# A change to a kernel

A Trainium2 kernel in raw Bass. Each change is traced through the code before it is run; then its result is given, and at the end why.

## The inputs

From the reference program:

~~~python
D_MODEL = 1024
BATCH = 1
SEQ = 256
DEPTH = 2
N_META = 16
Q_BLOCK = 128
ROPE_THETA = 500000.0
RMS_EPS = 1e-6
MLA_HEADS = 8
MLA_NOPE = 64
MLA_ROPE = 32
MLA_V = 64
MLA_Q_RANK = 384
MLA_KV_RANK = 256
DIFF_HEADS = 4
DIFF_DH = 64
DIFF_ROPE = DIFF_DH // 4
D_FF = -(-(8 * D_MODEL) // (3 * 256)) * 256
COL_Q_LAT = MLA_Q_RANK
COL_KV_LAT = MLA_KV_RANK
COL_K_ROPE = MLA_ROPE
COL_DIFF_Q = DIFF_HEADS * 2 * DIFF_DH
COL_DIFF_K = DIFF_HEADS * 2 * DIFF_DH
COL_DIFF_V = DIFF_HEADS * 2 * DIFF_DH
COL_GATE_A = D_MODEL
COL_GATE_B = D_MODEL
IN_COLS = COL_Q_LAT + COL_KV_LAT + COL_K_ROPE + COL_DIFF_Q + COL_DIFF_K + COL_DIFF_V + COL_GATE_A + COL_GATE_B
kernel_name = "hybrid_mla_diffattn_gated_block"
_drawn_inputs = setup_inputs
def setup_inputs(seed: int = 0) -> dict:
    key = jax.random.key(seed)
    ks = jax.random.split(key, 20)
    f32 = jnp.float32
    def w(k, shape, fan_in):
        return jax.random.normal(k, shape, f32) * (fan_in ** -0.5)
    def gain(k, shape):
        return 1.0 + 0.02 * jax.random.normal(k, shape, f32)
    return {
        "x": jax.random.normal(ks[0], (BATCH, SEQ, D_MODEL), f32),
        "meta_tokens": jax.random.normal(ks[1], (N_META, D_MODEL), f32),
        "norm_mix_pre": gain(ks[2], (DEPTH, D_MODEL)),
        "norm_mix_post": gain(ks[3], (DEPTH, D_MODEL)),
        "norm_ffn_pre": gain(ks[4], (DEPTH, D_MODEL)),
        "norm_ffn_post": gain(ks[5], (DEPTH, D_MODEL)),
        "w_in": w(ks[6], (DEPTH, D_MODEL, IN_COLS), D_MODEL),
        "mla_q_norm": gain(ks[7], (DEPTH, MLA_Q_RANK)),
        "mla_kv_norm": gain(ks[8], (DEPTH, MLA_KV_RANK)),
        "mla_w_uq": w(ks[9], (DEPTH, MLA_Q_RANK, MLA_HEADS * (MLA_NOPE + MLA_ROPE)), MLA_Q_RANK),
        "mla_w_ukv": w(ks[10], (DEPTH, MLA_KV_RANK, MLA_HEADS * (MLA_NOPE + MLA_V)), MLA_KV_RANK),
        "w_o_mla": w(ks[11], (DEPTH, MLA_HEADS * MLA_V, D_MODEL), MLA_HEADS * MLA_V),
        "diff_lambda": 0.1 * jax.random.normal(ks[12], (DEPTH, 4, DIFF_DH), f32),
        "diff_subln": gain(ks[13], (DEPTH, 2 * DIFF_DH)),
        "w_o_diff": w(ks[14], (DEPTH, DIFF_HEADS * 2 * DIFF_DH, D_MODEL), DIFF_HEADS * 2 * DIFF_DH),
        "w_out": w(ks[15], (DEPTH, D_MODEL, D_MODEL), D_MODEL),
        "w_gate_up": w(ks[16], (DEPTH, D_MODEL, 2 * D_FF), D_MODEL),
        "w_down": w(ks[17], (DEPTH, D_FF, D_MODEL), D_FF),
    }
def setup_inputs(seed=0):
    import zlib
    import numpy as np
    out = dict(_drawn_inputs(seed))
    spreads = {}
    factors = {'norm_ffn_post': 3.379,
     'mla_q_norm': 8.0,
     'mla_kv_norm': 7.302,
     'diff_lambda': 8.0,
     'diff_subln': 7.788}
    for name, (base, spread) in spreads.items():
        noise = np.random.default_rng([zlib.crc32(name.encode()), seed]).standard_normal(out[name].shape)
        drawn = base * np.exp(spread * noise) if base else spread * noise
        out[name] = __import__('jax').numpy.asarray(drawn.astype(out[name].dtype))
    for name, factor in factors.items():
        out[name] = (out[name] * factor).astype(out[name].dtype)
    return out
~~~

## The kernel

This version passes the check below. Parts that the changes do not touch are left out, as marked.

~~~python
import concourse.bass as bass
from concourse import mybir
from contextlib import ExitStack
import math
import numpy as np
P = 128
D_MODEL, SEQ, DEPTH, N_META = 1024, 256, 2, 16
TOK = SEQ + N_META
MLA_HEADS, NOPE, ROPE, MLA_V = 8, 64, 32, 64
Q_RANK, KV_RANK = 384, 256
DIFF_HEADS, DIFF_DH = 4, 64
DIFF_ROPE = DIFF_DH // 4
D_FF = -(-(8 * D_MODEL) // (3 * 256)) * 256
THETA, EPS = 500000.0, 1e-6
MLA_SCALE = 1.0 / math.sqrt(NOPE + ROPE)
DIFF_SCALE = 1.0 / math.sqrt(DIFF_DH)
LAM_INIT = [0.8 - 0.6 * math.exp(-0.3 * l) for l in range(DEPTH)]
MASKED = -1e30
KC = D_MODEL // P
QC, KVC = Q_RANK // P, KV_RANK // P
FC = D_FF // P
HW = NOPE + ROPE
DOWN_SPLIT = (6, 6, 5, 5)
HALF = D_MODEL // 2
TAIL = 8
SLOT = 8 * P
RING, RAW, AHEAD, BANKS = 8, 4, 6, 4
EXTRA = 2
HI_AHEAD = AHEAD + 1
CH = [(0, 16), (16, 144), (144, 272)]
KEYS = [(0, 128), (128, 256), (256, 272)]
B0, B1, A0, A1 = 0, 272, 272, 416
HEAD_SUMS = 448
E_COLS = A0 + 2 * P
T_A0, T_B0, T_A1, T_B1, T_B2 = 0, 128, 256, 272, 400
# ... lines 36 to 43 stand in the diff
PRE_MIX, NQ, NKV, NDIFF, POST_MIX, PRE_FFN, POST_FFN = range(NORMS)
PE_ADDS = {POST_MIX, POST_FFN, NORMS + POST_MIX, NORMS + POST_FFN}
LAST_NORM = NORMS * DEPTH - 1
CHUNKS = {PRE_MIX: KC, NQ: QC, NKV: KVC, POST_MIX: KC, PRE_FFN: KC, POST_FFN: KC}
ENDS = {"lat": [1] * 6, "dq": [1] * 4, "dk": [1] * 4, "dv": [1] * 4, "uq": [2, 2, 2], "ukv": [4, 4],
        "gate": [1] * 16, "oa": [2] * 4, "ob": [2] * 4, "out": [1] * 8, "gu": [1] * (2 * FC),
        "down": [0, 0, 0, 1] * KC}
TURNS = [("uq", 0), ("dv", 0), ("uq", 1), ("dv", 1), ("uq", 2), ("dv", 2), ("ukv", 0), ("dv", 3), ("ukv", 1)]
O_DQ = Q_RANK + KV_RANK + ROPE
O_DK = O_DQ + DIFF_HEADS * 2 * DIFF_DH
O_DV = O_DK + DIFF_HEADS * 2 * DIFF_DH
O_G = O_DV + DIFF_HEADS * 2 * DIFF_DH
G_MIXPRE, G_MIXPOST, G_FFNPRE, G_FFNPOST, G_Q, G_KV, G_SUB = 0, 8, 16, 24, 32, 35, 37
GAINS = 38
GAIN_COLS = 80
FIRST = 4
X_PARTS = [(0, 1), (1, 2), (2, 4), (4, 6), (6, 8)]
X_OF = [0, 1, 2, 2, 3, 3, 4, 4]
PIECES = [(0, 1), (1, 2), (2, 3), (3, 4), (4, 6), (6, 8)]
C_ID, C_MASK, C_MASKM, C_COSD, C_SIND, C_COSM, C_SINM = 0, 128, 256, 512, 784, 1056, 1328
C_ALL = 1600
def ends_of(l, name):
    return [1] * (FC - TAIL) + [0] * TAIL if name == "down" and l == DEPTH - 1 else ENDS[name]
class Plan:
    def __init__(self):
        self.slot, self.tile, self.name_of = {}, {}, []
        self.slot_done, self.tile_done = [], []
        done = 0
        for l in range(DEPTH):
            order = [(n, i) for n in ("lat", "dq", "dk") for i in range(len(ends_of(l, n)))] + TURNS
            order += [(n, i) for n in ("gate", "oa", "ob", "out", "gu", "down") for i in range(len(ends_of(l, n)))]
            for name, i in order:
# ... lines 76 to 90 left out
        self.bank, self.before = [], []
        last = {}
        for t, (l, name) in enumerate(self.name_of):
# ... lines 94 to 96 left out
            else:
                wide = name in ("lat", "dq", "dk", "uq", "dv") or name == "ukv" and i < MLA_HEADS // 2
# ... lines 99 to 117 left out
def build_trunk(nc: bass.Bass, xT, x_rows, first_weights, weights, lam_in, consts, gain_rows, out):
# ... lines 119 to 122 left out
    with ctx:
# ... lines 124 to 149 left out
        (q_t, dqk, v_tok, gates), at = place(att0, [
            ("q_t", [P, MLA_HEADS, TOK], f32), ("dqk_t", [P, 8, TOK], f32),
            ("v_tok", [P, 3, 1024], f32), ("gates", [P, 16, TOK], f32)])
        gates_last_at = at - 4 * TOK
        k_t = nc.alloc_sbuf_tensor_at("k_t", [P, MLA_HEADS, TOK], f32, offset=base + 4 * ((RAW + 2 * RING) * SLOT + GAIN_COLS + 3 * KC * TOK))
        lat_at = at
        (lat_hi, lat_lo), at = place(lat_at, [("lat_hi", [P, QC + KVC, TOK], f32r), ("lat_lo", [P, QC + KVC, TOK], f32r)])
        (e_t, pt, ptm), _ = place(lat_at, [("e_t", [P, 2, E_COLS], f32), ("pt", [P, 2, N_META + PT_COLS], f32), ("ptm", [P, UNITS, 16], f32)])
        assert _ <= at
        v_at = at
        (kv_t, dv_t), at = place(v_at, [("kv_t", [P, MLA_HEADS, TOK], f32), ("dv_t", [P, DIFF_HEADS, TOK], f32)])
        (am_hi, am_lo, od), _ = place(v_at, [("am_hi", [P, 4, TOK], f32r), ("am_lo", [P, 4, TOK], f32r),
                                             ("od", [P, DIFF_HEADS, TOK], f32)])
# ... lines 163 to 171 left out
        dqk_at = att0 + 4 * MLA_HEADS * TOK
# ... lines 173 to 203 left out
        ps = [ctx.enter_context(nc.psum_tensor(f"bank{i}", [P, 512], f32)) for i in range(8)]
# ... lines 205 to 228 left out
        pt_ready, pt_copied, pv_ready, out_hi, out_copied = (sem(n) for n in ("pt_ready", "pt_copied", "pv_ready", "out_hi", "out_copied"))
        eps_ready = sem("eps_ready")
        od_squared, od_ready, od_hi_ready, od_lo_ready = sem("od_squared"), sem("od_ready"), sem("od_hi_ready"), sem("od_lo_ready")
# ... lines 232 to 244 left out
        def emptied(engine, t, more=0):
            by, count = plan.emptied[t]
            engine.wait_ge(act_free if by == "act" else tile_free, count + more)
        def T0(l):
            return 0 if l < DEPTH - 1 else N_META
        def boundary_from(b):
            return N_META if b >= 2 * DEPTH - 1 else 0
        @block.sync
        def _(sp):
# ... lines 254 to 271 left out
            sp.dma_start(x_tok[0:N_META, 0, :], x_rows[0:N_META, 0:D_MODEL]).then_inc(rows_in, 16)
# ... lines 273 to 301 left out
        def _(act):
            def split(n, i=None, per=0):
# ... lines 304 to 309 left out
                if i is None and n in key_rotary_slots:
                    raw, pair = key_rotary_weights(n)
                    act.activation(pair[:, :, 0:ROPE], raw, ACT.Copy).then_inc(hi_ready, 1)
                    return
                act.activation(w_hi[:, n % RING, :], w_raw[:, n % RAW, :], ACT.Copy).then_inc(hi_ready, 1)
# ... lines 315 to 325 left out
            def latent_root(K, bank, width, t0):
# ... lines 327 to 330 left out
                for c in range(n):
                    mm = act.activation(std[K % 2][:, c:c + 1], ps[bank][:, c:c + 1], ACT.Sqrt, bias=eps_h[:, c + 3 - n:c + 4 - n], scale=1.0 / width)
                mm.then_inc(norm_std, 1)
# ... lines 334 to 336 left out
            def latent(l, i):
# ... lines 338 to 340 left out
                if l and i == 0:
                    act.wait_ge(pt_ready, UNITS * l)
                square(K, i if i < QC else i - QC, ps[bank_of(t)][:, c0:TOK], c0)
                act.activation(lat_hi[:, i, c0:], ps[bank_of(t)][:, c0:TOK], ACT.Copy,
                               scale=gain[:, l, G_Q + i:G_Q + i + 1]).then_inc(lat_ready_hi, 1)
            def root(K, bank, width, t0, heads=1, col=0):
# ... lines 347 to 350 left out
                act.activation(std[K % 2][:, 0:n], ps[bank][:, col:col + n], ACT.Sqrt, bias=eps, scale=1.0 / width).then_inc(norm_std, 1)
            def boundary(b, K, g, l):
                t0 = boundary_from(b)
                for c in range(KC):
                    act.wait_ge(r_ready, KC * (b - 1) + c + 1)
                    act.activation(hh[:, c, t0:], r[:, c, t0:], ACT.Copy, scale=gain[:, l, g + c:g + c + 1]).then_inc(h_hi, 1)
# ... lines 357 to 362 left out
            def first_hi(*chunks):
                for c in chunks:
                    act.wait_ge(x_in[X_OF[c]], 16)
                    act.activation(hh[:, c, :], r[:, c, :], ACT.Copy, scale=gain[:, 0, G_MIXPRE + c:G_MIXPRE + c + 1]).then_inc(h_hi, 1)
            def piece_split(i):
                act.wait_ge(piece_in[i], 16)
                a, b = PIECES[i]
                ins = act.activation(w_hi[:, 0:FIRST, a * P:b * P], piece_of(w_first, a, b), ACT.Copy)
# ... lines 371 to 400 left out
            for l in range(DEPTH):
                t0, K0 = T0(l), NORMS * l
                S = lambda name, i=0: plan.slot[l, name, i]
                TL = lambda name, i=0: plan.tile[l, name, i]
                for i in range(6):
# ... lines 406 to 409 left out
                    if i == (5 if l else 3):
                        act.wait_ge(pe_done, plan.tile_done[TL("lat") + 5])
                        act.activation(kr_low, ps[bank_of(TL("lat") + 5)][ROPE:2 * ROPE, 0:TOK], ACT.Copy).then_inc(kr_copied, 1)
# ... lines 413 to 420 left out
                act.activation(k_t[64:96, :, :], krope[64:96, None, :].to_broadcast([32, MLA_HEADS, TOK]), ACT.Copy).then_inc(kr_ready, 1)
                for n in range(S("dq") + 4, S("dk") + 4):
                    split(n + HI_AHEAD)
                for st, i in TURNS:
                    split(S(st, i) + HI_AHEAD)
                    if st == "uq" and i >= 1:
                        for j in (2 * i, 2 * i + 1):
                            t, h = TL("uq", j), 2 * j - 4
                            act.wait_ge(pe_done, plan.tile_done[t])
                            act.activation(q_t[0:NOPE, h, t0:], ps[bank_of(t)][0:NOPE, t0:TOK], ACT.Copy)
                            act.activation(q_t[0:NOPE, h + 1, t0:], ps[bank_of(t)][NOPE:, t0:TOK], ACT.Copy).then_inc(act_free, 1)
                    if st == "ukv":
                        for h in range(4 * i, 4 * i + 4):
                            emptied(act, TL("ukv", h))
                            act.activation(k_t[0:64, h, :], kv_t[0:64, h, :], ACT.Copy).then_inc(k_copied, 1)
                def v_evac(g):
                    act.wait_ge(v_ready, 3 * l + g + 1)
                    if g == 0:
                        act.wait_ge(v_padded, l + 1)
                    for c, (a, b) in enumerate(KEYS):
                        n = b - a
                        if g == 0:
                            act.activation(v_tok[0:n, c, 0:512], ps[4 + c][0:n, :], ACT.Copy).then_inc(v_copied, 1)
                        else:
                            act.activation(v_tok[0:n, c, 512 + 256 * (g - 1):768 + 256 * (g - 1)], ps[4 + c][0:n, 0:256], ACT.Copy).then_inc(v_copied, 1)
                def exps(u):
                    maps = [(4, 0, 0), (5, 1, 2)] if u < DIFF_HEADS else [(4 + u % 2, u % 2, 0)]
                    for m, (bank, e, s) in enumerate(maps):
                        act.wait_ge(negmax_ready, MAPS * l + first_map(u) + m + 1)
                        for part, (a, b) in enumerate(((B0, B1), (A0, A1))):
                            scale = DIFF_SCALE if u < DIFF_HEADS else pscale[:, part:part + 1]
                            last = act.activation(e_t[:, e, a:b], ps[bank][:, a:b], ACT.Exp, bias=mx[u % 2][:, s + part:s + part + 1],
# ... lines 453 to 464 stand in the diff
                    act.activation(pt[:, b, N_META:], ps[6][:, 0:PT_COLS], ACT.Copy).then_inc(pt_copied, 1)
                for i in range(16):
                    u = i - 4
                    if u < 0:
                        split(S("gate") + i + HI_AHEAD)
                        if i < 3:
                            v_evac(i)
                            if i == 1:
                                act.wait_ge(rope_done, 4 * (l + 1))
                                for q in range(4):
                                    act.activation(q_t[64:96, q::4, t0:], q_rot[32 * q:32 * q + 32, :, t0:], ACT.Copy).then_inc(q_placed, 1)
                            if i == 1 and l == 0:
                                act.wait_ge(lam_ready, 1)
                                act.activation(lam_e, lamp, ACT.Exp).then_inc(lam_exp, 1)
                        elif l == 0:
                            act.wait_ge(meta_shift, 1)
                            act.activation(pm[:, 1, 0:128], pm[:, 0, 0:128], ACT.Exp, scale=pscale[0:16, 2:3])
                            act.activation(pm[:, 1, 128:256], pm[:, 0, 128:256], ACT.Exp, scale=DIFF_SCALE).then_inc(meta_exp, 1)
                        continue
                    exps(u)
                    if u >= 1:
                        hi_out(u - 1)
                    split(S("gate") + i + HI_AHEAD)
                    if u == 0 and l == 0:
                        act.wait_ge(meta_pt, 1)
                        act.wait_ge(probs_padded, 1)
                        act.activation(ptm[0:16, :, :], ps[7][0:16, 256:256 + 16 * UNITS].rearrange("p (a b) -> p a b", a=UNITS), ACT.Copy).then_inc(meta_copied, 1)
                    if u == UNITS - 1:
# ... lines 493 to 499 stand in the diff
                for q in range(4):
                    emptied(act, TL("gate") + 4 * q + 3)
                    act.activation(gates[:, 4 * q:4 * q + 4, t0:], gates[:, 4 * q:4 * q + 4, t0:], ACT.Sigmoid).then_inc(sig_ready, 1)
                    if q % 2:
                        split(S("oa") + q // 2 + HI_AHEAD)
                for i in range(2, 4):
                    split(S("oa") + i + HI_AHEAD)
                    for d in range(2 * i - 4, 2 * i - 2):
                        act.wait_ge(od_ready, DIFF_HEADS * l + d + 1)
                        act.activation(od_hi[:, d, t0:], od[:, d, t0:], ACT.Copy, scale=gsub[:, l:l + 1]).then_inc(od_hi_ready, 1)
                def square_tile(K, t, m):
                    if m == KC - 2:
                        act.activation(idle_act, eps, ACT.Sqrt)
                    if m < KC - 1:
                        emptied(act, t)
                        square(K, m, y[:, m, t0:], t0)
                    else:
                        act.wait_ge(pe_done, plan.tile_done[t])
                        square(K, m, ps[bank_of(t)][:, t0:TOK], t0)
                def mix_split(m):
                    act.wait_ge(mix_ready, KC * l + m + 1)
                    act.activation(hh[:, m, t0:], gates[:, 8 + m, t0:], ACT.Copy).then_inc(mix_hi, 1)
                for i in range(4):
                    split(S("ob") + i + HI_AHEAD)
                    mix_split(2 * i)
                    mix_split(2 * i + 1)
                for m in range(KC):
                    split(S("out") + m + HI_AHEAD)
                    square_tile(K0 + POST_MIX, TL("out") + m, m)
                root(K0 + POST_MIX, 7, D_MODEL, t0)
                boundary(2 * l + 1, K0 + PRE_FFN, G_FFNPRE, l)
# ... lines 531 to 545 left out
                def hi_ff(j, i=None):
# ... lines 547 to 550 left out
                    act.activation(dst, src, ACT.Copy).then_inc(ff_hi_ready, 1)
# ... lines 552 to 567 left out
            for q in range(4):
                c, n = q // 2, q % 2
                act.activation(r_tok[:, c, n * HALF:(n + 1) * HALF], ps[4 + q][:, :], ACT.Copy).then_inc(r_tok_ready, 1)
# ... lines 571 to 583 left out
        def _(pool):
# ... lines 585 to 593 left out
                else:
                    pool.wait_ge(rope_done, 4 * l + i)
                pool.wait_ge(rope_in, 4 * l + i + 1)
                pool.tensor_tensor(dst, dst, src, ALU.add).then_inc(rope_done, 1)
            def constants_cast():
                pool.wait_ge(id_in, 16)
                pool.wait_ge(mask_in, 16)
                pool.wait_ge(pe_done, plan.tile_done[0])
                pool.tensor_copy(identb[:, :], ident)
                pool.tensor_copy(maskb[:, :], stage[:, 0, 0:P])
                pool.tensor_copy(maskmb[:, 0:128], stage[0:16, 0, 128:256])
                pool.tensor_copy(maskmb[:, 128:256], stage[0:16, 1, 0:128]).then_inc(const_ready, 1)
            for l in range(DEPTH):
                t0, K0 = T0(l), NORMS * l
                sum_squares(K0 + NQ, t0)
                sum_squares(K0 + NKV, 0)
                if l == 0:
                    constants_cast()
                    pool.wait_ge(const_ready, 2)
                rope_add(l, 0, krope[64:96, :], b_t[64:96, 0, :])
                pool.wait_ge(rope_done, 4 * l + 1)
                pool.memset(v_tok[:, 2, :], 0.0).then_inc(v_padded, 1)
                pool.wait_ge(v_padded, l + 1)
                rope_add(l, 1, dqk[:, 0:4, t0:], rot["dq"][:, :, t0:])
                pool.wait_ge(pe_done, plan.tile_done[plan.tile[l, "ukv", MLA_HEADS - 1]])
                rope_add(l, 2, dqk[:, 4:8, :], rot["dk"])
                rope_add(l, 3, q_rot[:, :, t0:], rot["uq"][:, :, t0:])
                pool.wait_ge(rope_done, 4 * (l + 1))
                if l == 0:
                    pool.memset(ptm[:, :, :], 0.0)
                pool.memset(e_t[:, :, A1:E_COLS], 0.0).then_inc(probs_padded, 1)
                if l == 0:
# ... lines 626 to 632 stand in the diff
                    pool.tensor_tensor(gates[:, 8 + m, t0:], gates[:, 8 + m, t0:], gates[:, m, t0:], ALU.add).then_inc(mix_ready, 1)
                sum_squares(K0 + POST_MIX, t0)
                sum_squares(K0 + PRE_FFN, t0)
                def product(j, i=None):
                    o = 0 if i is None else RING * i
                    p = 0 if i is None else 4 * i
                    J = FC * l + j
                    pool.wait_ge(silu_done, J + 1 + p)
                    emptied(pool, plan.tile[l, "gu", 0] + 2 * j + 1, o)
                    if J >= 2:
                        pool.wait_ge(ff_lo_ready, J - 1 + p)
                    pool.tensor_tensor(pbuf[:, j % 2, t0:], sbuf_[:, j % 2, t0:], ubuf[:, j % 2, t0:], ALU.mult).then_inc(ff_prod, 1)
                product(0)
                product(1)
                with pool.Fori(0, 5) as i:
                    for j in range(2, 6):
                        product(j, i)
                if l < DEPTH - 1:
                    sum_squares(K0 + POST_FFN, t0)
                    sum_squares(K0 + NORMS + PRE_MIX, 0)
        @block.vector
        def _(dve):
            steps = [0]
            def step(ins):
                steps[0] += 1
                ins.then_inc(dve_step, 1)
                return steps[0]
            def after(v):
                dve.wait_ge(dve_step, v)
            def split(n, i=None, per=0):
                if n >= plan.slots:
                    return
# ... lines 665 to 688 left out
            def residual(b, K, gp, lp, t0):
                parts, made = (tres, rstd_q), {}
                def product(c):
                    if c >= 2:
                        dve.wait_ge(r_ready, KC * (b - 1) + c - 1)
                    ins = dve.scalar_tensor_tensor(out=parts[c % 2][:, t0:], in0=y[:, c, t0:], scalar=gain[:, lp, gp + c:gp + c + 1],
# ... lines 695 to 699 left out
                def add(c):
# ... lines 701 to 704 left out
                    dve.tensor_tensor(r[:, c, t0:], r[:, c, t0:], parts[c % 2][:, t0:], ALU.add).then_inc(r_ready, 1)
# ... lines 706 to 756 left out
            def lambda_sums():
                dve.wait_ge(lam_loaded, 16)
                emptied(dve, plan.tile[0, "ukv", MLA_HEADS - 1])
# ... lines 760 to 772 left out
            for l in range(DEPTH):
                t0, K0 = T0(l), NORMS * l
                S = lambda name, i=0: plan.slot[l, name, i]
                TL = lambda name, i=0: plan.tile[l, name, i]
# ... lines 777 to 804 left out
                def query_scales(K, n):
                    dve.wait_ge(norm_rec, K + 1)
                    col = rec[K % 2]
                    step(dve.tensor_scalar(pscale[:, 0:1], col[:, n - 1:n], MLA_SCALE, None, ALU.mult))
                    v = step(dve.tensor_scalar(pscale[:, 1:2], col[:, n - 2:n - 1], MLA_SCALE, None, ALU.mult))
                    if n == 3:
                        dve.tensor_scalar(pscale[:, 2:3], col[:, 0:1], MLA_SCALE, None, ALU.mult)
# ... lines 812 to 839 left out
                for st, i in TURNS:
# ... lines 841 to 848 left out
                    elif st == "ukv":
# ... lines 850 to 853 left out
                    elif i == 0:
# ... lines 855 to 861 left out
                def unit_maps(u):
                    return [(4, 0, 0), (5, 1, 2)] if u < DIFF_HEADS else [(4 + u % 2, u % 2, 0)]
                def negmax(u):
                    U = UNITS * l + u
                    if U >= 2:
                        dve.wait_ge(probs_ready, U - 1)
                    for m, (bank, e, s) in enumerate(unit_maps(u)):
                        dve.wait_ge(scores_ready, MAPS * l + first_map(u) + m + 1)
                        dve.reduce_max(mx[u % 2][:, s:s + 1], ps[bank][:, B0:B1], AX.X)
                        v = step(dve.reduce_max(mx[u % 2][:, s + 1:s + 2], ps[bank][:, A0:A1], AX.X))
                        after(v)
                        if u < DIFF_HEADS:
                            dve.tensor_scalar(mx[u % 2][:, s:s + 2], mx[u % 2][:, s:s + 2], -DIFF_SCALE, None, ALU.mult).then_inc(negmax_ready, 1)
                        else:
                            dve.tensor_tensor(mx[u % 2][:, s:s + 2], mx[u % 2][:, s:s + 2], nscale, ALU.mult).then_inc(negmax_ready, 1)
                def probs(u):
                    M = MAPS * l + first_map(u)
                    s = sm[u % 2]
                    e = unit_maps(u)[0][1]
                    dve.wait_ge(exp_ready, M + 1)
                    v = step(dve.reciprocal(s[:, 0:2], s[:, 0:2]))
                    after(v)
                    step(dve.tensor_scalar(e_t[:, e, B0:B1], e_t[:, e, B0:B1], s[:, 0:1], None, ALU.mult))
                    ins = dve.tensor_scalar(e_t[:, e, A0:A1], e_t[:, e, A0:A1], s[:, 1:2], None, ALU.mult)
                    if u >= DIFF_HEADS:
                        ins.then_inc(probs_ready, 1)
                        return
                    step(ins)
                    dve.wait_ge(exp_ready, M + 2)
                    v = step(dve.reciprocal(s[:, 2:4], s[:, 2:4]))
                    after(v)
                    v = step(dve.tensor_scalar(s[:, 2:4], s[:, 2:4], neglam[:, l:l + 1], None, ALU.mult))
                    after(v)
                    for part, (a, b), done in ((1, (A0, A1), probs_first), (0, (B0, B1), probs_ready)):
                        dve.scalar_tensor_tensor(out=e_t[:, 0, a:b], in0=e_t[:, 1, a:b], scalar=s[:, 2 + part:3 + part],
# ... lines 897 to 909 stand in the diff
                    if u < 0:
                        split(S("gate") + i + AHEAD)
                        if i == 0 and l == 0:
                            lambda_sums()
                        if i == 2 and l == 0:
                            lambdas()
                        if i == 3 and l == 0:
                            m3 = lambda a: a.rearrange("p (a b) -> p a b", a=16)
                            dve.wait_ge(meta_scores, 1)
                            v = step(dve.reduce_max(mxm, m3(ps[7][0:16, 0:256]), AX.X))
                            after(v)
                            dve.tensor_tensor(m3(pm[:, 0, :]), m3(ps[7][0:16, 0:256]), mxm[:, :, None].to_broadcast([16, 16, 16]),
                                              ALU.subtract).then_inc(meta_shift, 1)
                            dve.wait_ge(meta_exp, 1)
                            v = step(dve.reduce_sum(mxm, m3(pm[:, 1, :]), AX.X))
                            after(v)
                            v = step(dve.reciprocal(mxm, mxm))
                            after(v)
                            v = step(dve.tensor_scalar(mxm[:, 12:16], mxm[:, 12:16], neglam[0:16, 0:1], None, ALU.mult))
                            after(v)
                            v = step(dve.tensor_tensor(m3(pm[:, 2, :]), m3(pm[:, 1, :]), mxm[:, :, None].to_broadcast([16, 16, 16]), ALU.mult))
                            after(v)
                            dve.tensor_tensor(pm[:, 2, 128:192], pm[:, 2, 128:192], pm[:, 2, 192:256], ALU.add).then_inc(meta_probs, 1)
                        if i == 3:
                            negmax(0)
                        gate(i)
                        continue
                    if u:
                        negmax(u)
                    probs(u)
                    if u >= 1:
                        out_part(u - 1)
                    split(S("gate") + i + AHEAD)
                    gate(i)
                out_part(UNITS - 1)
                K = K0 + NDIFF
                recip(K, t0, DIFF_HEADS)
                for m in range(KC):
# ... lines 948 to 950 left out
                    if m == 2:
                        dve.wait_ge(norm_bc, K + 1)
                        for d in range(DIFF_HEADS):
                            dve.tensor_tensor(od[:, d, t0:], ps[4 + d][:, 64 + t0:64 + TOK], od[:, d, t0:], ALU.mult).then_inc(od_ready, 1)
                    if m in (4, 5):
                        for d in (2 * m - 8, 2 * m - 7):
                            dve.wait_ge(od_hi_ready, DIFF_HEADS * l + d + 1)
# ... lines 958 to 1048 left out
        def _(pe):
            def slot_ready(n, i=None):
                pe.wait_ge(lo_ready, n + 1 + (0 if i is None else RING * i))
            def bank_free(t, i=None, per=0):
                if i is not None:
                    emptied(pe, t - BANKS, per * i)
                elif plan.before[t] is not None:
# ... lines 1056 to 1062 left out
            def tile(t, n, at, width, src, t0, i=None, per=0, inside=None):
                bank_free(t, i, per)
                for k, (a, b) in enumerate(src):
                    if inside and k in inside:
                        inside[k]()
                    mm = block(t, n, at + k * width, width, a, b, t0, k == 0, k == len(src) - 1, ahead=0 if i is None else per)
                mm.then_inc(pe_done, 1)
            def first_tiles(tiles, ready):
# ... lines 1071 to 1074 left out
                def low(k):
                    pe.wait_ge(lo_sem, base + k + 1)
                    for t, n, src, t0 in tiles:
                        mm = pe.matmul(ps[bank_of(t)][:, t0:TOK], w_hi[:, n % RING, k * P:(k + 1) * P], src[k][1],
                                       start=False, stop=k == KC - 1)
                        if k == KC - 1:
                            mm.then_inc(pe_done, 1)
# ... lines 1082 to 1090 left out
            def start_tiles(src):
                for i, (a, b) in enumerate(PIECES):
# ... lines 1093 to 1108 left out
                    for k in range(a, b):
                        for t in range(FIRST):
                            mm = pe.matmul(ps[t][:, :TOK], w_lo[:, t, k * P:(k + 1) * P], src[k][0], start=False, stop=k == KC - 1)
                            if k == KC - 1:
                                mm.then_inc(pe_done, 1)
            def key_rotary_tile(t, n, src):
                bank_free(t)
                pe.matmul(ps[bank_of(t)][0:2 * ROPE, 0:TOK], w_hi[:, n % RING, 0:2 * ROPE], src[0][0], start=True, stop=False)
                for k, (x_hi, x_lo) in enumerate(src):
                    at = 2 * ROPE * k
                    pe.matmul(ps[bank_of(t)][0:ROPE, 0:TOK], w_hi[:, n % RING, at:at + ROPE], x_lo, start=False, stop=False)
                    if k:
                        mm = pe.matmul(ps[bank_of(t)][0:2 * ROPE, 0:TOK], w_hi[:, n % RING, at:at + 2 * ROPE], x_hi, start=False, stop=k == KC - 1)
                mm.then_inc(pe_done, 1)
            def first_spread():
                pe.wait_ge(id_in, 16)
                pe.wait_ge(norm_rec, 1)
                for c, (a, _) in enumerate(CH):
                    mm = pe.transpose(ps[7][:, 64 + a:64 + a + P], rec[0][:, c:c + 1].to_broadcast([P, P]), ident)
                mm.then_inc(norm_bc, 1)
            def sums(a, bank, col, srcs, count=True, last_ready=None):
                chunks = token_chunks(a)
                for s, src in enumerate(srcs):
                    if s:
                        last_ready()
                    for c, (t_a, _) in enumerate(chunks):
                        last = s == len(srcs) - 1 and c == len(chunks) - 1
                        mm = pe.matmul(ps[bank][:, col + c:col + c + 1], src[:, t_a:t_a + P], ones, start=s == 0 and c == 0, stop=last)
                if count:
                    mm.then_inc(norm_sum, 1)
            def norm_sums(K, bank, t0):
# ... lines 1140 to 1144 left out
                parts = [acc[:, K % 2, :]] + ([sq[:, plan.sq_place[K, CHUNKS[k] - 1], :]] if K in PE_ADDS else [])
                sums(t0, bank, 0, parts, last_ready=lambda: pe.wait_ge(sq_ready, plan.sq0[K] + CHUNKS[k]))
            def spread(K, bank, t0, col=0, count=True):
                for c, (a, _) in enumerate(token_chunks(t0)):
                    mm = pe.transpose(ps[bank][:, 64 + a:64 + a + P], rec[K % 2][:, col + c:col + c + 1].to_broadcast([P, P]), ident)
                if count:
                    mm.then_inc(norm_bc, int(count))
# ... lines 1152 to 1164 left out
            for l in range(DEPTH):
                t0, K0 = T0(l), NORMS * l
                S = lambda name, i=0: plan.slot[l, name, i]
                TL = lambda name, i=0: plan.tile[l, name, i]
# ... lines 1169 to 1197 left out
                for st, i in TURNS:
# ... lines 1199 to 1202 left out
                    elif st == "uq":
# ... lines 1204 to 1208 left out
                def v_transposes(g):
# ... lines 1210 to 1217 left out
                    for c, (a, b) in enumerate(KEYS):
                        for s in range(4):
                            if g == 0:
                                mm = pe.transpose(ps[4 + c][0:b - a, s * P:(s + 1) * P], dv_t[:, s, a:b], ident)
                            else:
                                mm = pe.transpose(ps[4 + c][0:b - a, s * MLA_V:(s + 1) * MLA_V], kv_t[NOPE:, 4 * (g - 1) + s, a:b], ident[NOPE:, NOPE:])
                    mm.then_inc(v_ready, 1)
                def qk(u, a, b):
                    if u < DIFF_HEADS:
                        return [(dqk[o:o + 64, u, a:b], dqk[o:o + 64, 4 + u, :]) for o in (0, 64)]
                    h = u - DIFF_HEADS
                    return [(q_t[0:96, h, a:b], k_t[0:96, h, :])]
                def keys_ready():
# ... lines 1231 to 1233 left out
                    pe.wait_ge(k_copied, MLA_HEADS * (l + 1))
                def meta_rows():
# ... lines 1236 to 1238 left out
                    for m, (q, k) in enumerate(maps):
                        mm = pe.matmul(ps[7][0:16, 16 * m:16 * m + 16], q, k[:, 0:16], start=False, stop=m == 15)
                        if m == 11:
                            mm.then_inc(meta_half, 1)
                            pe.wait_ge(meta_half, 1)
                    mm.then_inc(meta_scores, 1)
                def meta_transposes():
                    pe.wait_ge(meta_probs, 1)
                    for u in range(UNITS):
                        m = 8 + u if u < DIFF_HEADS else u - DIFF_HEADS
                        mm = pe.matmul(ps[7][0:16, 256 + 16 * u:272 + 16 * u], pm[:, 2, 16 * m:16 * m + 16], ident[0:16, 0:16],
                                       start=True, stop=True)
                    mm.then_inc(meta_pt, 1)
                def scores(u):
                    U = UNITS * l + u
                    if U:
                        pe.wait_ge(exp_ready, MAPS * l + first_map(u))
                    banks = (ps[4], ps[5]) if u < DIFF_HEADS else (ps[4 + u % 2],)
                    for bank, (q_b, k) in zip(banks, qk(u, 144, 272)):
                        pe.matmul(bank[:, B0:B1], q_b, k, start=True, stop=False)
                    for bank, (q_a, k) in zip(banks, qk(u, 16, 144)):
                        pe.matmul(bank[:, A0:A1], q_a, k[:, 0:144], start=False, stop=False)
                    for bank in banks:
                        diagonals = bank[:, 144:432].rearrange("p (a b) -> p a b", a=2)[:, :, 0:P]
                        pe.matmul(diagonals, identb[:, :], maskb[:, None, :].to_broadcast([P, 2, P]), start=False, stop=True).then_inc(scores_ready, 1)
                def head_sums(d):
                    pe.wait_ge(od_squared, l + 1)
                    sums(t0, 6, HEAD_SUMS + len(token_chunks(t0)) * d, [b_t[:, d, :]], d == DIFF_HEADS - 1)
                def first_scores():
                    pe.wait_ge(v_copied, 9 * (l + 1))
                    scores(0)
                def transposes(u):
                    if u < DIFF_HEADS:
                        pe.wait_ge(probs_first, DIFF_HEADS * l + u + 1)
                    else:
                        pe.wait_ge(probs_ready, UNITS * l + u + 1)
                    if u == 0:
                        pe.wait_ge(probs_padded, l + 1)
                    e = e_t[:, 0 if u < DIFF_HEADS else u % 2, :]
                    for end, src in ((T_A1 + 16, A0 + P), (T_A0 + P, A0), (T_B2 + 16, B0 + 2 * P), (T_B0 + P, B0), (T_B1 + P, B0 + P)):
                        if u < DIFF_HEADS and end == T_B2 + 16:
                            pe.wait_ge(probs_ready, UNITS * l + u + 1)
# ... lines 1281 to 1300 stand in the diff
                    if u == -1:
                        inside = {4: first_scores}
                    elif u == 0 and l == 0:
                        inside = {2: meta_transposes}
                    elif u > 0:
                        scores(u)
                        inside = {2: lambda: pv(u - 1)}
                        if u >= UNITS - DIFF_HEADS:
                            inside[5] = lambda: head_sums(u - (UNITS - DIFF_HEADS))
                    slot_ready(S("gate") + i)
                    tile(TL("gate") + i, S("gate") + i, 0, P, late, t0, inside=inside)
                    if u >= 0:
                        transposes(u)
                    elif i < 3:
                        v_transposes(i)
                        if i == 2:
                            keys_ready()
                            if l == 0:
                                pe.wait_ge(const_ready, 2)
                                meta_rows()
                K = K0 + NDIFF
                def two_half_tiles(st, src, chunk_ready):
                    slot_ready(S(st))
                    bank_free(TL(st))
                    bank_free(TL(st) + 1)
                    for k in range(4):
                        chunk_ready(k)
                        for m in range(2):
                            mm = block(TL(st) + m, S(st), (m * 4 + k) * P, P, *src[k], t0, k == 0, k == 3)
                            if k == 3:
                                mm.then_inc(pe_done, 1)
                src = [(am_hi[:, k, t0:], am_lo[:, k, t0:]) for k in range(4)]
# ... lines 1333 to 1339 stand in the diff
                        slot_ready(S("oa") + m // 2)
                    tile(TL("oa") + m, S("oa") + m // 2, (m % 2) * 4 * P, P, src, t0)
                    if m == 2:
                        pe.wait_ge(norm_rec, K + 1)
                        for d in range(DIFF_HEADS):
                            spread(K, 4 + d, t0, len(token_chunks(t0)) * d, count=d == DIFF_HEADS - 1)
                src = [(od_hi[:, k, t0:], od_lo[:, k, t0:]) for k in range(4)]
                two_half_tiles("ob", src, lambda k: pe.wait_ge(od_lo_ready, DIFF_HEADS * l + k + 1))
                for m in range(2, KC):
                    if m % 2 == 0:
                        slot_ready(S("ob") + m // 2)
                    tile(TL("ob") + m, S("ob") + m // 2, (m % 2) * 4 * P, P, src, t0)
                first_tiles([(TL("out") + q, S("out") + q, late, t0) for q in range(2)], (mix_hi, mix_lo, KC * l))
                for m in range(2, KC):
                    slot_ready(S("out") + m)
                    tile(TL("out") + m, S("out") + m, 0, P, late, t0)
                post_norm(K0 + POST_MIX)
                g0, gt = S("gu"), TL("gu")
                first_tiles([(gt + q, g0 + q, late, t0) for q in range(BANKS)], (h_hi, h_lo, KC * (2 * l + 1)))
                for j in range(4, 4 + RING):
                    slot_ready(g0 + j)
                    tile(gt + j, g0 + j, 0, P, late, t0, inside={0: lambda: norm_sums(K0 + PRE_FFN, 7, t0), 4: lambda: norm_spread(K0 + PRE_FFN, 7, t0)} if j == 4 else None)
                with pe.Fori(1, 5) as i:
                    for j in range(4, 4 + RING):
                        slot_ready(g0 + j, i)
                        tile(gt + j, g0 + j, 0, P, late, t0, i=i, per=RING)
                if l == DEPTH - 1:
                    continue
                d0, dt = S("down"), TL("down")
                for m in range(KC):
                    t = dt + m
                    bank_free(t)
                    k = 0
                    for j, cnt in enumerate(DOWN_SPLIT):
                        n = d0 + 4 * m + j
                        slot_ready(n)
                        for q in range(cnt):
                            if m == 0:
                                pe.wait_ge(ff_lo_ready, FC * l + k + 1)
                            mm = block(t, n, q * P, P, ff_hi[:, k, t0:], ff_lo[:, k, t0:], t0, k == 0, k == FC - 1)
                            k += 1
                        mm.then_inc(pe_done, 1)
                post_norm(K0 + POST_FFN)
            for q in range(4):
                a, f0 = N_META + P * (q // 2), 4 * (q % 2)
                for f in range(4):
                    mm = pe.transpose(ps[4 + q][:, f * P:(f + 1) * P], r[:, f0 + f, a:a + P], ident)
            mm.then_inc(r_turned, 1)
            d0, g_last = S("down"), TL("gu") + 2 * FC
            def part(k, c, n):
                at, n0 = N_META + P * c, (d0 + k) % RING
# ... lines 1391 to 1397 left out
            for k in range(FC - TAIL):
                slot_ready(d0 + k)
                pe.wait_ge(ff_lo_ready, FC * (DEPTH - 1) + k + 1)
                for c in range(2):
                    for n in range(2):
                        mm = part(k, c, n)
                mm.then_inc(pe_done, 1)
            for k in range(FC - TAIL, FC):
                slot_ready(d0 + k)
                pe.wait_ge(ff_lo_ready, FC * (DEPTH - 1) + k + 1)
                for n in range(2):
                    mm = part(k, 0, n)
                    if k == FC - 1:
                        mm.then_inc(o_done, 1)
            for n in range(2):
                for k in range(FC - TAIL, FC):
                    mm = part(k, 1, n)
                mm.then_inc(o_done, 1)
# ... lines 1416 to 1435 left out
def pack_weights(w_in, w_uq, w_ukv, w_oa, w_ob, w_out, w_gu, w_down):
# ... lines 1437 to 1441 left out
    def put(n, parts):
        at = 0
        for a in parts:
            packed[n, :, at:at + a.shape[1]] = a
            at += a.shape[1]
    for l in range(DEPTH):
        S = lambda name, i=0: plan.slot[l, name, i]
# ... lines 1449 to 1454 left out
        heads = w_uq[l].reshape(Q_RANK, MLA_HEADS, HW)
# ... lines 1456 to 1458 left out
        for h in range(MLA_HEADS):
# ... lines 1460 to 1510 left out
~~~

## The check

Each version is built for the chip and then run in the instruction-level simulator with its race detector on. The run must end, and the outputs must be finite and agree with the reference within bounds. A version can fail by a data race, a semaphore race, a deadlock, NaN or inf, wrong values, a read of memory that it has not written, or a refusal by the build. The simulator fills memory that was never written with NaN and refuses most reads of bytes that still belong to an earlier tile.

## Change 1, to the kernel above

~~~diff
--- before.py
+++ after.py
@@ -36,8 +36,13 @@
 PT_COLS = 416
 UNITS = DIFF_HEADS + MLA_HEADS
 MAPS = 2 * DIFF_HEADS + MLA_HEADS
+PRODUCTS = DIFF_HEADS + MLA_HEADS // 2
 def first_map(u):
     return 2 * u if u < DIFF_HEADS else u + DIFF_HEADS
+def products_to(u):
+    return u + 1 if u < DIFF_HEADS else DIFF_HEADS + (u - DIFF_HEADS) // 2 + 1
+def ends_product(u):
+    return u < DIFF_HEADS or (u - DIFF_HEADS) % 2 == 1
 def token_chunks(t0):
     return [c for c in CH if c[0] >= t0]
 NORMS = 7
@@ -453,12 +458,10 @@
                                                   scale=scale, accum_out=sm[u % 2][:, s + part:s + part + 1])
                         last.then_inc(exp_ready, 1)
                 def hi_out(u):
-                    if u < DIFF_HEADS:
+                    if u < DIFF_HEADS or not ends_product(u):
                         return
-                    h = u - DIFF_HEADS
-                    o = 64 * (h % 2)
-                    act.wait_ge(pv_ready, UNITS * l + u + 1)
-                    act.activation(am_hi[o:o + 64, h // 2, t0:], ps[7][o:o + 64, t0:TOK], ACT.Copy).then_inc(out_hi, 1)
+                    act.wait_ge(pv_ready, PRODUCTS * l + products_to(u))
+                    act.activation(am_hi[:, (u - DIFF_HEADS) // 2, t0:], ps[7][:, t0:TOK], ACT.Copy).then_inc(out_hi, 1)
                 def pt_evac(u):
                     act.wait_ge(pt_ready, UNITS * l + u + 1)
                     b = u % 2
@@ -493,7 +496,7 @@
                         act.activation(idle_act, eps, ACT.Sqrt)
                     pt_evac(u)
                     if u == 5:
-                        act.wait_ge(out_copied, UNITS * l + 4)
+                        act.wait_ge(out_copied, PRODUCTS * l + DIFF_HEADS)
                         act.activation(b_t[:, :, t0:], od[:, :, t0:], ACT.Square).then_inc(od_squared, 1)
                 root(K0 + NDIFF, 6, 2 * DIFF_DH, t0, DIFF_HEADS, HEAD_SUMS)
                 hi_out(UNITS - 1)
@@ -626,7 +629,7 @@
                     pool.wait_ge(meta_copied, 1)
                     for u in range(UNITS):
                         if u >= 2:
-                            pool.wait_ge(pv_ready, u - 1)
+                            pool.wait_ge(pv_ready, products_to(u - 2))
                         pool.tensor_copy(pt[:, u % 2, 0:N_META], ptm[:, u, :]).then_inc(meta_placed, 1)
                 for m in range(KC):
                     emptied(pool, plan.tile[l, "ob", m])
@@ -897,13 +900,12 @@
                                                  in1=e_t[:, 0, a:b], op0=ALU.mult, op1=ALU.add).then_inc(done, 1)
                 def out_part(u):
                     if u < DIFF_HEADS:
-                        dve.wait_ge(pv_ready, UNITS * l + u + 1)
+                        dve.wait_ge(pv_ready, PRODUCTS * l + products_to(u))
                         dve.tensor_copy(od[:, u, t0:], ps[7][:, t0:TOK]).then_inc(out_copied, 1)
-                    else:
-                        h = u - DIFF_HEADS
-                        o = 64 * (h % 2)
-                        dve.wait_ge(out_hi, MLA_HEADS * l + h + 1)
-                        dve.tensor_tensor(am_lo[o:o + 64, h // 2, t0:], ps[7][o:o + 64, t0:TOK], am_hi[o:o + 64, h // 2, t0:].bitcast(f32),
+                    elif ends_product(u):
+                        k = (u - DIFF_HEADS) // 2
+                        dve.wait_ge(out_hi, MLA_HEADS // 2 * l + k + 1)
+                        dve.tensor_tensor(am_lo[:, k, t0:], ps[7][:, t0:TOK], am_hi[:, k, t0:].bitcast(f32),
                                           ALU.subtract).then_inc(out_copied, 1)
                 for i in range(16):
                     u = i - 4
@@ -1281,20 +1283,26 @@
                         mm = pe.transpose(ps[6][:, end - P:end], e[:, src:src + P], ident)
                     mm.then_inc(pt_ready, 1)
                 def pv(u):
-                    U = UNITS * l + u
-                    pe.wait_ge(pt_copied, U + 1)
-                    if U:
-                        pe.wait_ge(out_copied, U)
-                    col = P * u if u < DIFF_HEADS else P * (DIFF_HEADS + (u - DIFF_HEADS) // 2)
-                    v = [v_tok[:, c, col:col + P] for c in range(3)]
-                    p = pt[:, u % 2, N_META:]
+                    pe.wait_ge(pt_copied, UNITS * l + u + 1)
+                    if not ends_product(u):
+                        return
+                    if l or u:
+                        pe.wait_ge(out_copied, PRODUCTS * l + products_to(u) - 1)
                     if l == 0:
                         pe.wait_ge(meta_placed, u + 1)
-                        pe.matmul(ps[7][:, 0:TOK], v[0], pt[:, u % 2, 0:TOK], start=True, stop=False)
+                    if u < DIFF_HEADS:
+                        parts = [(u, 0, P, P * u)]
                     else:
-                        pe.matmul(ps[7][:, 16:TOK], v[0], p[:, T_A0:T_A1], start=True, stop=False)
-                    pe.matmul(ps[7][:, 128:TOK], v[1], p[:, T_A1:T_B2], start=False, stop=False)
-                    pe.matmul(ps[7][:, 256:TOK], v[2], p[:, T_B2:PT_COLS], start=False, stop=True).then_inc(pv_ready, 1)
+                        col = P * (DIFF_HEADS + (u - DIFF_HEADS) // 2)
+                        parts = [(u - 1, 0, MLA_V, col), (u, MLA_V, P, col + MLA_V)]
+                    first_at = 0 if l == 0 else N_META
+                    for unit, a, b, col in parts:
+                        pe.matmul(ps[7][a:b, first_at:TOK], v_tok[:, 0, col:col + b - a], pt[:, unit % 2, first_at:N_META + T_A1], start=True, stop=False)
+                    for unit, a, b, col in parts:
+                        pe.matmul(ps[7][a:b, 128:TOK], v_tok[:, 1, col:col + b - a], pt[:, unit % 2, N_META + T_A1:N_META + T_B2], start=False, stop=False)
+                    for unit, a, b, col in parts:
+                        mm = pe.matmul(ps[7][a:b, 256:TOK], v_tok[:, 2, col:col + b - a], pt[:, unit % 2, N_META + T_B2:], start=False, stop=True)
+                    mm.then_inc(pv_ready, 1)
                 for i in range(16):
                     u = i - 4
                     inside = None
@@ -1333,7 +1341,7 @@
                 def heads_ready(k):
                     if k == 1:
                         pv(UNITS - 1)
-                    pe.wait_ge(out_copied, UNITS * l + DIFF_HEADS + 2 * (k + 1))
+                    pe.wait_ge(out_copied, PRODUCTS * l + DIFF_HEADS + k + 1)
                 two_half_tiles("oa", src, heads_ready)
                 for m in range(2, KC):
                     if m % 2 == 0:
~~~

### Trace

1. The hunks in order:
- Constants: `PRODUCTS` = 4 + 4 = 8 per layer; `products_to` and `ends_product` are new.
- ACT `hi_out`: one 128-partition copy of bank 7 into `am_hi` per head pair. It touches `pv_ready` and `out_hi`.
- ACT at `u == 5`: a new count on `out_copied`.
- Pool, layer 0: a new count on `pv_ready` before writes to `pt[:, u % 2, 0:N_META]`.
- DVE `out_part`: one 128-partition subtract per pair into `am_lo`. It touches `out_hi` and `out_copied`.
- PE `pv`: even heads only wait; odd heads issue six matmuls into the two halves of bank 7.
- PE `heads_ready`: a new count on `out_copied`.

2. Helper values. `products_to(u)` gives 1, 2, 3, 4 for u = 0..3, then 5, 5, 6, 6, 7, 7, 8, 8 for u = 4..11. `ends_product` is true for 0..3, 5, 7, 9 and 11, which is eight products. `pv_ready` rises once per product, by the final `mm.then_inc(pv_ready, 1)`, so eight per layer. `out_copied` rises four times by `tensor_copy` and four times by the subtract, also eight. `out_hi` rises four times per layer, matching `MLA_HEADS // 2 * l + k + 1`.

3. Operand shapes of `pv`. At l = 0, `first_at` = 0: the output 0:272 is 272 wide, and the moving operand 0:16+256 is 272. At l = 1 the output is 16:272 = 256 and the moving operand 16:272 = 256. Second matmul: output 128:272 = 144, moving operand 272:416 = 144. Third: output 256:272 = 16, moving operand 416:432 = 16, and `pt` is 16 + 416 = 432 wide. All agree, and each maps to the same `T_` range as the removed lines.

4. Are the stationary columns those of the right head? For u = 5, col = 128·4 = 512, so parts are (4, 0, 64, 512) and (5, 64, 128, 576). `v_evac(1)` stores head s at 512 + 64·s, so heads 0 and 1 sit at 512 and 576. For u = 11, col = 128·7 = 896, and heads 6 and 7 are at 768 + 128 = 896 and 960. Reusing `col` as the loop variable harms nothing, since `parts` is already built. Unit u−1 is even and reads `pt[:, 0]`; unit u reads `pt[:, 1]`. The values match.

5. Do two `start=True` matmuls in bank 7 destroy each other? The first writes partitions 0:64, quadrants 0 and 1; the second writes 64:128, quadrants 2 and 3. The Trainium skill's PSUM page says the clear covers the bank times the written quadrants, and that groups in different quadrants are independent. The later `start=False` matmuls at 128: and 256: find set bits on columns the first matmul wrote in the same quadrants, so they add. Output starts at 0 and 64 are legal column positions; contraction stays 128, so these are column tiles, not different row tiles. No stale accumulation arises.

6. Does one increment on the last matmul cover both halves? The skill's TensorE page states that matmuls start and end in program order, across tiles too, and that one increment on the last is sound. So `pv_ready` = 5 means all six matmuls of pair (4, 5) have landed.

7. `pt` must now hold unit 4 until pair (4, 5) is multiplied. Who overwrites `pt[:, 0]` next? `pt_evac(6)` does, after `act.wait_ge(pt_ready, UNITS * l + u + 1)` = 7 at l = 0. That increment comes from `transposes(6)`, issued after the gate tile whose `inside` runs `pv(5)`. In-order completion on PE puts the read of both slots before the evacuation. `pt_evac(5)` writes slot 1, last read by `pv(3)`, issued in iteration u = 4. `pt_evac(7)` writes slot 1 after `transposes(7)`, behind `pv(5)`. Trip u = 11: slot 1 was last read by `pv(9)`, in iteration 10. Two slots suffice.

8. The meta columns are written by Pool, away from that path. Unit 6 waits `products_to(4)` = 5, the completed pair (4, 5), not merely four products; unit 7 also waits 5. Units 4 and 5 wait 3 and 4. Unit 10 waits 7 and unit 11 waits 7, after pair (8, 9). On the read side `pv(5)` waits `meta_placed` 6, covering the copies for units 4 and 5. There is no cycle: placement 6 needs only `pv_ready` 4, and `pv(5)` needs placement 6.

9. Could the early return expose bank 6? `transposes(u)` overwrites `ps[6]`, which `pt_evac(u-1)` reads. `pe.wait_ge(pt_copied, UNITS * l + u + 1)` stands before the return, so for u = 5 `pv(4)` still holds PE until evacuation of unit 4 is complete. `head_sums`, at `inside[5]`, follows that wait at `inside[2]`. The deliberate position of the wait settles it.

10. Bank 7 reuse. `pv(5)` waits `out_copied` 5−1 = 4, the copy of unit 3; `pv(7)` waits 5; `pv(11)` waits 7. At l = 1, `pv(0)` waits 8+1−1 = 8 and `pv(5)` waits 12. For a pair, DVE increments only after ACT's `out_hi`, so both readers of bank 7 are finished and never overlap each other: ACT reads, then DVE.

11. ACT's lost waits: even-unit `hi_out` no longer waits `pv_ready`. In its iterations ACT runs `exps(u)`, `hi_out(u-1)` and later `pt_evac(u)`. `pt` protection was traced through `pt_ready`. `e_t` reuse passes through `negmax_ready`, which follows `scores_ready`; `scores(u)` is issued after `transposes(u-1)`. DVE's lost even-unit `out_hi` wait fed only the subtract. Nothing visible depends on either.

12. Progress of one pair. Iteration 6: PE issues `scores(6)`, then `pv(5)` in the gate tile, needing `pt_copied` 6 from ACT's iteration 5 and `out_copied` 4 from DVE's iteration 4. ACT `hi_out(5)` waits `pv_ready` 5; DVE `out_part(5)` waits `out_hi` 1. Every source is earlier, so nothing loops. `od_squared` waits 8l + 4, reached by `out_part(3)` in DVE iteration 4, and covers all four `od` units.

13. The tail. `heads_ready(0)` waits 8l + 5, pair (4, 5), which is chunk 0. `heads_ready(1)` issues `pv(11)`, which waits `out_copied` 8l + 7 from `out_part(9)`; it then waits 6. Chunks 2 and 3 wait 7 and 8. ACT's `hi_out(11)` follows `root`, fed by `head_sums(3)` in the preceding gate tile, so it is reachable. The spreads into banks 4..7 come at m = 2, after the wait for 8, so bank 7 is already evacuated.

14. `am_hi` and `am_lo` alias `kv_t`. The new writes cover both halves of chunk k, but no earlier than the old odd-head write. `v_copied` 9 and `k_copied` gate `first_scores` and `keys_ready`, so `kv_t` is already consumed. ACT writing f32r and DVE reading one PSUM plus one SBUF input keep their legal form. Both inputs now start at partition 0.

15. Some waits near bank 7 (lines 1210–1217, 1236–1238, 706–756) are left out, so a stale count there cannot be excluded or assumed. The riskiest new access is the late read of `pt[:, 0]` for unit u−1. It is closed by `pt_ready` on `transposes(u)`, behind `pv(u-1)`, for ACT and by `products_to(u - 2)` for Pool. The forecast is that the version passes.

Verdict before the run: it passes the check (chance of passing: 90 in 100).

### Result

The version passed the check. It also gave the right result on a Trainium2 chip.

## Why change 1 passed

A near version failed with a data race:

~~~text
PsumBankConflict: PSUM bank conflict (core 0): PE WRITE(bank6) and the earlier Activation READ(bank6) both use PSUM bank 6, partitions 0-31, and nothing orders them: the earlier instruction is Activation instruction #149 and engine PE is only synchronized with Activation instructions through #146.
Prior Instruction I-728 : ACT Activation wait:S[pt_ready]>=9 out=[dt.float32@pt_78_set+16:[[864, 128], [1, 416]]] in=[dt.float32@bank6_set:[[512, 128], [1, 416]], 0, 1, 0] func=ActivationFunctionType.Copy  update:S[pt_copied]++1
[cut]
~~~

From that version to this one:

~~~diff
--- before.py
+++ after.py
@@ -1284,7 +1284,7 @@
                     mm.then_inc(pt_ready, 1)
                 def pv(u):
+                    pe.wait_ge(pt_copied, UNITS * l + u + 1)
                     if not ends_product(u):
                         return
-                    pe.wait_ge(pt_copied, UNITS * l + u + 1)
                     if l or u:
                         pe.wait_ge(out_copied, PRODUCTS * l + products_to(u) - 1)
~~~

The change could most easily have broken at bank 6. An even head's `pv(u)` now issues no matmul and returns early, yet its `pe.wait_ge(pt_copied, UNITS * l + u + 1)` also keeps PE off bank 6 until `pt_evac(u)` has read it. This version keeps that wait above `if not ends_product(u): return`; the near version had it below.

The near version's message names the ACT read that waits `pt_ready` >= 9. That is `pt_evac(8)` in layer 0, and head unit 8 ends no product. In trip u = 9, `scores(9)` orders PE only behind unit 8's exps, and `pv(8)` returns without waiting. The next bank 6 write is `head_sums(1)` at `inside[5]`, whose `od_squared` wait was met trips earlier. It is likely the PE write, which the message does not identify. `transposes(9)` still waits `probs_ready`, reached only after ACT's `exps(9)`, which is queued behind `pt_evac(8)`. That also fits the message naming unit 8 and not 4 or 6, since `head_sums` starts at u = 8.

The rule is in the message and the PSUM page: two engines in one bank and quadrant must be ordered, even at disjoint columns. The split product in bank 7 holds because its halves lie in different quadrants.

The trace in hindsight. The forecast was right. Step 9 decided it: it saw that the `pt_copied` wait stands before the early return and that `head_sums` at `inside[5]` follows it. It put `transposes` first, whereas the near version's message fits `head_sums(1)` better, but the closing line covers both. Steps 5 and 6 gave the quadrant and completion-order rules for the split product, and steps 7 and 8 closed the longer life of `pt`; recounting the waits (5, 5, 7, 7 on Pool; 4, 5, 7 on PE) gives the same values. Step 15's doubt about stale waits in left-out lines is settled for this version by the pass and the correct chip result.

To carry over. When a change makes a step return early because its main work is merged into a later one, check which other buffers its waits protected. Here a wait for a copied operand also guarded a PSUM bank against a small write at other columns of the same bank.
